# A change to a kernel

A Trainium2 kernel in raw Bass. Each change is traced through the code before it is run; then its result is given, and at the end why.

## The inputs

From the reference program:

~~~python
D_MODEL = 1024
BATCH = 1
SEQ = 512
DEPTH = 2
NORM_EPS = 1e-6
ROPE_BASE = 10000.0
RW_HEADS = 4
RW_HEAD_DIM = 64
RW_DIM = RW_HEADS * RW_HEAD_DIM
RW_DECAY_RANK = 32
RW_A_RANK = 32
RW_V_RANK = 32
RW_GATE_RANK = 64
RW_GN_EPS = 64e-5
RW_IN = 3 * RW_DIM + RW_DECAY_RANK + RW_A_RANK + RW_GATE_RANK
RET_HEADS = 4
RET_HEAD_DIM = 64
RET_DIM = RET_HEADS * RET_HEAD_DIM
RET_CHUNK = 128
RET_IN = 4 * RET_DIM
MLA_HEADS = 8
MLA_NOPE = 64
MLA_ROPE = 32
MLA_V = 64
MLA_Q_RANK = 384
MLA_KV_RANK = 256
MLA_DIM = MLA_HEADS * MLA_V
MLA_IN = MLA_Q_RANK + MLA_KV_RANK + MLA_ROPE
ATTN_BLOCK = 128
IN_DIM = RW_IN + RET_IN + MLA_IN
MIX_DIM = RW_DIM + RET_DIM + MLA_DIM
D_FF = -(-(8 * D_MODEL) // (3 * 256)) * 256
N_EVEN = (DEPTH + 1) // 2
N_ODD = DEPTH // 2
RG_WIDTH = D_MODEL
RG_HEADS = 8
RG_HEAD_DIM = RG_WIDTH // RG_HEADS
RG_CONV = 4
RG_C = 8.0
RG_CONV_LEFT = 2
SC_WIDTH = D_MODEL
SC_CONV = 3
SC_CONV_LEFT = 1
EVEN_IN = 2 * RG_WIDTH + 4 * SC_WIDTH
GLA_HEADS = 4
def setup_inputs(seed=0):
    out = dict(first_inputs(seed))
    for name, value in second_inputs(seed + 1).items():
        if name != "x":
            out[name + "_2"] = value
    return out
def setup_inputs(seed=0):
    import zlib
    import numpy as np
    out = dict(_drawn_inputs(seed))
    spreads = {}
    factors = {'rw_gn_b': 3.125,
     'rw_v0': 28.192,
     'mla_q_norm': 3.71,
     'rg_gate_b_2': 8.0,
     'rw_v1': 6.404,
     'rw_v2': 6.641}
    for name, (base, spread) in spreads.items():
        noise = np.random.default_rng([zlib.crc32(name.encode()), seed]).standard_normal(out[name].shape)
        drawn = base * np.exp(spread * noise) if base else spread * noise
        out[name] = jnp.asarray(drawn.astype(out[name].dtype))
    for name, factor in factors.items():
        out[name] = (out[name] * factor).astype(out[name].dtype)
    return out
~~~

## The kernel

This version passes the check below. Parts that the changes do not touch are left out, as marked.

~~~python
from contextlib import ExitStack
import numpy as np
import concourse.bass as bass
from concourse import mybir
ALU = mybir.AluOpType
ACT = mybir.ActivationFunctionType
F32 = mybir.dt.float32
F32R = mybir.dt.float32r
I32 = mybir.dt.int32
AX_X = mybir.AxisListType.X
P = 128
D = 1024
T = 512
NT = T // P
# ... lines 15 to 18 left out
RW_DIM = RW_H * RW_HD
# ... lines 20 to 22 left out
RW_CHUNK = 64
NC = T // RW_CHUNK
# ... lines 25 to 37 left out
SLOTS = 2
SLOT = 2048
NEG = -3.0e38
LEVELS = (2, 4, 8, 16, 32)
# ... lines 42 to 45 left out
for _l in range(DEPTH):
    for _name, _n in (("attn_norm", DT), ("mu", RW_PA), ("w0", 2), ("a0", 2), ("k_k", 2), ("k_a", 2),
                      ("r_k", 2), ("gn_w", 2), ("gn_b", 2), ("v0", 2), ("q_norm", QT), ("kv_norm", KVT),
                      ("ffn_norm", DT)):
        _par(f"{_name}{_l}", _n)
_par("final_norm", DT)
for _name, _n in (("even_pre", DT), ("even_post", DT), ("conv_w", 4 * DT), ("conv_b", DT), ("gate_b", 4 * DT),
                  ("lam", 2 * DT), ("sc_w", 3 * DT), ("odd_pre", DT), ("odd_post", DT), ("b_gate", 2 * GLA_H),
                  ("gla_norm", 2)):
    _par(_name, _n)
NPAR = sum(c for _, c in PAR.values())
CON = {}
def _con(name, n):
    CON[name] = (sum(c for _, c in CON.values()), n)
_con("ident", P)
_con("ones", P)
# ... lines 62 to 71 stand in the diff
_con("carry", T)
NCON = sum(c for _, c in CON.values())
def constants():
    c = np.zeros((P, NCON), np.float32)
    def put(name, a):
        o, n = CON[name]
        c[:, o:o + n] = a
    i = np.arange(P)
    row, col = i[:, None], i[None, :]
    same = row // RW_CHUNK == col // RW_CHUNK
    put("ident", np.eye(P))
    put("ones", 1.0)
    put("ones64", same)
    rot = np.zeros((P, P))
# ... lines 86 to 90 left out
    put("rot_ret", rot)
    rot = np.zeros((P, MLA_ROPE))
# ... lines 93 to 95 left out
        else:
            rot[MLA_NOPE + m - 16, m] = 1.0
    put("rot_mla", rot)
    put("ident_heads", np.eye(P)[:, :RW_HD] + np.eye(P)[:, RW_HD:])
    put("upper", same & (row <= col))
# ... lines 101 to 110 stand in the diff
        np.float32(10000.0) ** (-(np.float32(2) * (i % 16).astype(np.float32)) / np.float32(32)),
    ], axis=1)
    put("inv_freq", inv)
    gap = np.arange(T)[None, :] - i[:, None]
    for h in range(RET_H):
        o, _ = CON["decay"]
        gamma = 1.0 - 2.0 ** (-5.0 - h)
        c[:, o + h * T:o + (h + 1) * T] = np.where(gap >= 0, gamma ** np.maximum(gap, 0), 0.0) * 64 ** -0.5
    put("carry", (np.arange(T) % GLA_CHUNK != 0)[None, :])
# ... lines 120 to 167 left out
        return np.concatenate([cols(w, s, P) for s in starts], axis=1)
# ... lines 169 to 212 left out
    return np.concatenate([out[name].ravel() for name, _ in slab_plan()])
def pack_gates(x):
    return np.ascontiguousarray(x["rg_gate_w_2"][0].reshape(4, DT, P, P).transpose(2, 1, 0, 3).reshape(P, DT, 4 * P))
def pack_params(x):
    a = np.zeros((P, NPAR), np.float32)
    def put(name, v):
        o, n = PAR[name]
        a[:, o:o + n] = v.reshape(n, P).T
    for l in range(DEPTH):
        for name, src in (("attn_norm", "attn_norm"), ("mu", "rw_mu"), ("w0", "rw_w0"), ("a0", "rw_a0"),
                          ("k_k", "rw_k_k"), ("k_a", "rw_k_a"), ("r_k", "rw_r_k"), ("gn_w", "rw_gn_w"),
                          ("gn_b", "rw_gn_b"), ("q_norm", "mla_q_norm"), ("kv_norm", "mla_kv_norm"),
                          ("ffn_norm", "ffn_norm")):
# ... lines 226 to 258 left out
        self.sem, self.value = None, 0
    def up(self, sem):
        self.given[id(sem)] = self.given.get(id(sem), 0) + 1
        self.sem, self.value = sem, self.given[id(sem)]
        return sem
    def next(self, sem, n=1):
        self.seen[id(sem)] = self.seen.get(id(sem), 0) + n
        return self.seen[id(sem)]
def two_blocks(nc, x_in, pos_in, slabs_in, par_in, small_in, gates_in, con_in, out):
    with ExitStack() as ctx:
        def sb(name, shape, dt=F32):
            return ctx.enter_context(nc.sbuf_tensor(name, shape, dt))
        def sem(name):
            return ctx.enter_context(nc.semaphore(name))
# ... lines 273 to 299 left out
        def A(t, n=1):
            return arena[:, t:t + n, :]
# ... lines 302 to 305 left out
        def cst(name):
            o, n = CON[name]
            return con[:, o:o + n]
# ... lines 309 to 320 left out
        psum_ready, act_released, dve_released = sem("psum_ready"), sem("act_released"), sem("dve_released")
        act_done, dve_done, pool_done = sem("act_done"), sem("dve_done"), sem("pool_done")
# ... lines 323 to 349 left out
        mix_ret_ready = sem("mix_ret_ready")
# ... lines 351 to 357 left out
        lower_off_ready = sem("lower_off_ready")
        inverse_ready = sem("inverse_ready")
        end_diagonal_ready = sem("end_diagonal_ready")
        transition_ready = sem("transition_ready")
        state_ready = sem("state_ready")
        outputs_ready = sem("outputs_ready")
# ... lines 364 to 415 left out
        def finished(key):
            return book[key][0] + 1
        def bank(key):
            return banks[book[key][0] % BANKS]
        def taken(key):
            _, who, count = book[key]
            return released[who], count
        block = ctx.enter_context(nc.Block())
        @block.tensor
        def _(pe):
            cnt = Count()
            def group(key, owner):
                n = len(order)
                if n >= BANKS:
                    _, who, count = book[order[n - BANKS]]
                    pe.wait_ge(released[who], count)
                owned[owner].append(key)
                book[key] = (n, owner, len(owned[owner]))
                order.append(key)
                return banks[n % BANKS]
# ... lines 436 to 483 left out
            def token_major(out, name, j, start, stop):
                high, low = split_slab(name)
                js = slice(j * P, (j + 1) * P)
# ... lines 487 to 513 left out
            def low_rank(l, n, r):
                w = small[:, LORA + l * RW_DIM:LORA + (l + 1) * RW_DIM]
                for hp in range(2):
                    gemm(("z", l, n, hp), "act", rows, [w[r, hp * P:(hp + 1) * P]], [A(16)[r, 0, :]])
# ... lines 518 to 585 left out
            def retention(l):
# ... lines 587 to 608 left out
                for hp in range(2):
                    pe.wait_ge(*taken(("ry", l, hp)))
                    gemm(("rss", l, hp), "act", rows, [cst("ones64")], [A(41 + hp)[:, 0, :]])
            def rwkv(l):
                pe.wait_ge(bonus_product_ready, cnt.next(bonus_product_ready))
                for hp in range(2):
                    gemm(("bonus", l, hp), "dve", rows, [cst("ones64")], [A(37 + hp)[:, 0, :]])
                pe.wait_ge(scan_inputs_ready, cnt.next(scan_inputs_ready))
                pe.wait_ge(values_ready, cnt.next(values_ready))
                for n, src in enumerate((14, 33, 35, 27)):
                    if src == 27:
                        pe.wait_ge(k_carried, cnt.next(k_carried))
                    for hp in range(2):
                        b = group(("tok", l, n, hp), "act")
                        for j in range(NT):
                            mm = pe.transpose(b[:, j * P:(j + 1) * P], A(src + hp)[:, 0, j * P:(j + 1) * P],
# ... lines 625 to 703 stand in the diff
                    for c0 in range(0, NC - 1, 2):
                        j = c0 // 2
                        for hp in range(2):
                            o = j * P + hp * 64
                            for n, (left, right) in enumerate(terms):
                                for e in range(2):
                                    hd = 2 * hp + e
                                    for c in range(c0, min(c0 + 2, NC - 1)):
                                        r = slice(64 * (c % 2), 64 * (c % 2) + 64)
                                        mm = pe.matmul(ways[c % 2][64 * e:64 * e + 64, o:o + 64], tokm(left, j, hd)[r],
# ... lines 714 to 751 stand in the diff
                    bk = group(("st", l, c), "dve")
                    for hp in range(2):
                        o = hp * 64
                        for e in range(2):
                            er = slice(64 * e, 64 * e + 64)
# ... lines 757 to 776 stand in the diff
                    gemm(("yvar", l, hp), "act", rows, [cst("ones64")], [A(51 + hp)[:, 0, :]])
            pe.wait_ge(ones_loaded, 16)
            for l in range(DEPTH):
                pair(f"in{l}_r", [("pa", l, 0), ("pa", l, 1)], ["dve"] * 2, parts_step, lambda: norm_sum(("attn", l)))
                pair(f"in{l}_k", [("pa", l, 2), ("pa", l, 3)], ["dve"] * 2)
# ... lines 782 to 806 left out
                for m in range(DT // 2):
                    w = out_weights(m)
                    bk = group(("o", l, m), "dve")
# ... lines 810 to 827 left out
                            split_gemm(("up", l, 0), "dve", split_tiles(both, DT * P, DT), fn_parts, parts_step)
# ... lines 829 to 857 left out
            for m in range(2):
                w = split_tiles(split_slab(f"even_out{m}"), 0, 2 * DT)
                bk = group(("eo", m), "act")
# ... lines 861 to 913 left out
            def gla_scores(hd):
                pe.wait_ge(gla_inputs_ready, cnt.next(gla_inputs_ready))
                for d in range(2):
                    b = group(("gs", hd, d), "dve")
                    for j in range(NT):
                        js = slice(j * P, (j + 1) * P)
                        mm = pe.matmul(b[:, js], gla_t(hd, d, 2)[:, js], gla_t(hd, d, 1)[:, js], start=(j == 0), stop=(j == NT - 1))
                    mm.then_inc(psum_ready, 1)
                for d in range(2):
                    b = group(("gkt", hd, d), "act")
                    for j in range(NT):
                        js = slice(j * P, (j + 1) * P)
# ... lines 926 to 931 left out
                for steps in GLA_PARTS:
                    ways = [group(("gkv", hd, d, steps), "dve") for d in range(2)]
# ... lines 934 to 942 left out
            def gla_outputs(hd):
# ... lines 944 to 946 left out
                for eh in range(2):
                    b = group(("go", hd, eh), "act")
                    for j in range(NT):
                        js = slice(j * P, (j + 1) * P)
# ... lines 951 to 974 left out
            for m in range(DT // 2):
                w = split_tiles(split_slab(f"odd_out{m // 2}"), (m % 2) * DT * P, DT)
                bk = group(("oo", m), "act")
# ... lines 978 to 992 left out
        def _(act):
            cnt = Count()
            f = act.activation
            def copy_out(key, dst, rows=slice(0, P), n=T, scale=1.0, func=ACT.Copy):
                act.wait_ge(psum_ready, finished(key))
                b = bank(key)
                f(dst, b[rows, 0:n], func, scale=scale).then_inc(cnt.up(act_released), 1)
# ... lines 1000 to 1005 left out
            def prepare(name):
                for n in range(len(splits), min(split_index[name] + 2, len(split_slabs))):
                    slab, cols = plan[slab_index[split_slabs[n]]]
                    at = slab_index[slab]
# ... lines 1010 to 1026 left out
            for l in range(DEPTH):
# ... lines 1028 to 1064 left out
                for n in range(2):
                    act.wait_ge(psum_ready, finished(("rv", l, n)))
                    b = bank(("rv", l, n))
                    for i in range(2):
                        ins = f(A(21 + n)[:, 0, i * 256:(i + 1) * 256], b[:, i * 256:(i + 1) * 256], ACT.Copy,
                                scale=rstd_token[:, 2 * n + i:2 * n + i + 1])
                        ins.then_inc(cnt.up(act_released if i else act_done), 1)
# ... lines 1072 to 1088 left out
                for n, (dst, bias) in enumerate(((25, "w0"), (29, "a0"))):
                    for hp in range(2):
                        act.wait_ge(psum_ready, finished(("z", l, n, hp)))
                        b = bank(("z", l, n, hp))
                        f(A(dst + hp)[:, 0, :], b[:, :], ACT.Sigmoid, bias=pr(f"{bias}{l}", hp)).then_inc(cnt.up(act_released), 1)
                act.wait_ge(praw_used, cnt.next(praw_used, 3))
                for u in range(MLA_H * NT):
# ... lines 1096 to 1101 left out
                    f(A(47 + u % 3)[:, 0, 0:n], b[:, 0:n], ACT.Exp, bias=stat[:, 1, u:u + 1],
                                 scale=MLA_SCALE, accum_out=stat[:, 2, u:u + 1]).then_inc(cnt.up(act_released), 1)
# ... lines 1104 to 1119 left out
                if l:
                    for hp in range(2):
                        act.wait_ge(psum_ready, finished(("vgate", l, hp)))
                        b = bank(("vgate", l, hp))
                        f(A(hp)[:, 0, :], b[:, :], ACT.Sigmoid, bias=pr(f"v0{l}", hp)).then_inc(cnt.up(act_released), 1)
                for hp in range(2):
                    act.wait_ge(psum_ready, finished(("ry", l, hp)))
                    b = bank(("ry", l, hp))
                    f(A(39 + hp)[:, 0, :], b[:, :], ACT.Copy).then_inc(cnt.up(act_done), 1)
                    f(A(41 + hp)[:, 0, :], b[:, :], ACT.Square).then_inc(cnt.up(act_released), 1)
# ... lines 1130 to 1132 left out
                prepare(f"out{l}_0")
                for n in range(4):
                    for hp in range(2):
                        dst = A((41, 43, 45, 47)[n], 2).rearrange("p a (j d) -> p (a j) d", d=RW_DIM)
                        act.wait_ge(psum_ready, finished(("tok", l, n, hp)))
# ... lines 1138 to 1154 stand in the diff
                        dst = A(to, 2).rearrange("p a (j d) -> p (a j) d", d=RW_DIM)
                        f(dst[:, :, hp * P:(hp + 1) * P], b[:, :].rearrange("p (j d) -> p j d", d=P), ACT.Copy).then_inc(cnt.up(act_released), 1)
                for n in range(2):
                    copy_out(("Nc", l, n), A(27 + n)[:, 0, 0:(4 - n) * P], n=(4 - n) * P)
                for k in MIX_ORDER[0:4]:
# ... lines 1160 to 1168 stand in the diff
                for hp in range(2):
                    deviation(("yvar", l, hp), A(51 + hp)[:, 0, :], RW_HD, 1)
                act.wait_ge(mix_rw_ready, cnt.next(mix_rw_ready))
                for k in MIX_ORDER[6:8]:
                    high(MIX_HIGH[k], A(k)[:, 0, :])
# ... lines 1174 to 1211 left out
            def recurrence(m):
                for d in range(2):
                    for g in range(2):
# ... lines 1215 to 1218 left out
                        f(A(26 + 2 * d + g)[:, 0, :], b[:, :], ACT.Sigmoid,
                                     bias=pr("gate_b", (d * 2 + g) * DT + m)).then_inc(cnt.up(act_released), 1)
# ... lines 1221 to 1260 left out
            for m in range(DT):
                act.wait_ge(residual_ready, cnt.next(residual_ready))
                f(R(HN_HIGHS[m]), h[:, m, :], ACT.Copy, scale=pr("odd_pre", m)).then_inc(cnt.up(high_ready), 1)
# ... lines 1264 to 1284 left out
            for n in range(4):
# ... lines 1286 to 1292 left out
                for jj in range(2):
                    act.wait_ge(psum_ready, finished(("gv", n, jj)))
                    b = bank(("gv", n, jj))
                    dst = A(8 + 4 * jj, 4).rearrange("p (i a) d -> p i (a d)", i=2)
# ... lines 1297 to 1344 left out
        def _(dve):
# ... lines 1346 to 1383 left out
            def prepare(name):
                for n in range(len(splits), min(split_index[name] + 2, len(split_slabs))):
                    slab, cols = plan[slab_index[split_slabs[n]]]
                    at = slab_index[slab] % SLOTS
# ... lines 1388 to 1435 left out
            for l in range(DEPTH):
# ... lines 1437 to 1482 left out
                for m in range(RW_PA):
# ... lines 1484 to 1488 left out
                    dst = A(10 + m)[:, 0, :]
# ... lines 1490 to 1579 left out
                for hp in range(2):
                    dve.wait_ge(*taken(("z", l, 0, hp)))
                    dve.tensor_tensor_scan(A(27 + hp)[:, 0, :], cst("carry"), A(25 + hp)[:, 0, :], 0.0, MUL, ADD).then_inc(cnt.up(dve_done), 1)
                dve.wait_ge(cnt.sem, cnt.value)
                tt(A(25, 2), A(27, 2), A(25, 2), SUB).then_inc(cnt.up(decay_summed), 1)
                for u in range(MLA_H * NT + 3):
                    if u < MLA_H * NT:
# ... lines 1587 to 1590 left out
                        tt(diag, diag, cst("causal"), ADD).then_inc(cnt.up(dve_done), 1)
# ... lines 1592 to 1596 left out
                    if 0 <= w < MLA_H * NT:
# ... lines 1598 to 1602 left out
                        cp(A(50 + w % 2)[:, 0, 0:n], b[:, 0:n]).then_inc(cnt.up(dve_released), 1)
                        dve.reciprocal(stat[:, 3, w:w + 1], stat[:, 2, w:w + 1]).then_inc(cnt.up(dve_done), 1)
                    w = u - 3
                    if w >= 0:
# ... lines 1607 to 1611 left out
                        ts(A(43 + i)[:, 0, hd * 64:(hd + 1) * 64], b[:, 0:64], stat[:, 3, w:w + 1], None,
                                      MUL).then_inc(cnt.up(dve_released), 1)
# ... lines 1614 to 1647 left out
                for hp in range(2):
                    off = 0
                    for j in range(NT):
                        n = T - j * P
                        for hd in (2 * hp, 2 * hp + 1):
                            dve.wait_ge(psum_ready, finished(("rs", l, hd, j)))
                            b = bank(("rs", l, hd, j))
                            dst = flat(43 + 5 * hp, 5)[:, (hd % 2) * 1280 + off:(hd % 2) * 1280 + off + n]
                            tt(dst, b[:, 0:n], con[:, o + hd * T:o + hd * T + n], MUL).then_inc(cnt.up(dve_released), 1)
# ... lines 1657 to 1662 left out
                for hp in range(2):
# ... lines 1664 to 1666 left out
                    dve.wait_ge(cnt.sem, cnt.value)
                    tt(A(2 + hp)[:, 0, :], y, A(23 + hp)[:, 0, :], MUL).then_inc(cnt.up(mix_ret_ready if hp else dve_done), 1)
                dve.wait_ge(values_ready, cnt.next(values_ready))
                for hp in range(2):
                    dve.wait_ge(psum_ready, finished(("bonus", l, hp)))
# ... lines 1672 to 1705 stand in the diff
                    dve.wait_ge(psum_ready, finished(("G", l, 1)))
                    width = (NC - 1 + 1 - n) // 2 * P
                    tt(A(49 + n)[:, 0, 0:width], bank(("G", l, n))[:, 0:width], A(51 + n)[:, 0, 0:width],
# ... lines 1709 to 1731 stand in the diff
                    tt(new, bank(("st", l, c))[:, 0:P], A(27 + c % 2)[:, 0, c // 2 * P:(c // 2 + 1) * P],
                       ADD).then_inc(cnt.up(dve_released), 1)
                    dve.wait_ge(cnt.sem, cnt.value)
                    cp(stat[:, 0, 0:1], stat[:, 1, 0:1]).then_inc(cnt.up(state_ready), 1)
                    if c in fillers:
                        fillers[c]()
                for k in MIX_ORDER[0:6]:
                    low(k, A(k)[:, 0, :], MIX_HIGH[k])
                for hp in range(2):
# ... lines 1741 to 1743 left out
                    stt(y, b[:, :], -1.0 / RW_HD, y, MUL, ADD).then_inc(cnt.up(dve_released), 1)
# ... lines 1745 to 1760 left out
                for half in range(2):
                    for j in range(half * FH, (half + 1) * FH):
# ... lines 1763 to 1771 left out
                        tt(a, A(j % 2)[:, 0, :], b[:, :], MUL).then_inc(cnt.up(dve_released), 1)
# ... lines 1773 to 1777 left out
                    if half == 0:
                        for m in range(DT):
# ... lines 1780 to 1782 left out
                            tt(h[:, m, :], h[:, m, :], b[:, :], ADD).then_inc(cnt.up(dve_released), 1)
# ... lines 1784 to 1918 left out
            def gla_states(hd):
# ... lines 1920 to 1932 left out
                for parts in (GLA_PARTS[0:2], GLA_PARTS[2:4]):
# ... lines 1934 to 1940 left out
                    for step in sorted({step for steps in parts for step in steps}):
                        dve.wait_ge(cnt.sem, cnt.value)
                        for d in range(2):
                            c = step if d == 0 else NC - 1 - step
                            fresh, last = kv[d, step]
# ... lines 1946 to 1950 left out
                            if last:
                                ins.then_inc(cnt.up(dve_released), 1)
# ... lines 1953 to 2002 left out
        def _(pool):
            cnt = Count()
            pool.wait_ge(con_loaded, 16)
            for l in range(DEPTH):
                pool.wait_ge(krope_ready, cnt.next(krope_ready))
                pool.wait_ge(psum_ready, finished(("rv", l, 1)))
                src = A(30)[64:96]
                pool.tensor_copy(A(31, 8)[64:96], src.broadcast_to((32, 8, T))).then_inc(cnt.up(krope_spread), 1)
# ... lines 2011 to 2013 left out
                if l:
# ... lines 2015 to 2017 left out
                    pool.tensor_tensor(first, first, gate, ALU.mult).then_inc(cnt.up(pool_done), 1)
# ... lines 2019 to 2025 left out
                pool.tensor_tensor(A(12, 2), A(12, 2), A(35, 2), ALU.mult).then_inc(cnt.up(k_decayed), 1)
                pool.wait_ge(r_decayed, cnt.next(r_decayed))
                pool.wait_ge(cnt.sem, cnt.value)
                chunked = lambda t: A(t, 2).rearrange("p a (c t) -> p (a c) t", t=RW_CHUNK)
# ... lines 2030 to 2044 stand in the diff
                    eye = cst("ident_heads")[:, None, None, :].broadcast_to((P, NT, 2, RW_HD))
                    ends = decay_end[:, :, n::2].rearrange("p a j -> p j a")[:, :, :, None].broadcast_to((P, NT, 2, RW_HD))
                    pool.tensor_tensor(diagonal, eye, ends, ALU.mult).then_inc(cnt.up(end_diagonal_ready if n else pool_done), 1)
            total = A(8)[:, 0, :]
# ... lines 2049 to 2056 left out
        @block.sync
        def _(sp):
# ... lines 2059 to 2064 left out
            at = 0
            for n, (name, cols) in enumerate(plan):
# ... lines 2067 to 2072 left out
                src = slabs_in[at:at + P * cols].rearrange("(p n) -> p n", p=P)
                sp.dma_start(ring[:, n % SLOTS, 0:cols], src).then_inc(slab_loaded[n % SLOTS], 16)
# ... lines 2075 to 2109 left out
~~~

## The check

Each version is built for the chip and then run in the instruction-level simulator with its race detector on. The run must end, and the outputs must be finite and agree with the reference within bounds. A version can fail by a data race, a semaphore race, a deadlock, NaN or inf, wrong values, a read of memory that it has not written, or a refusal by the build. The simulator fills memory that was never written with NaN and refuses most reads of bytes that still belong to an earlier tile.

## Change 1, to the kernel above

~~~diff
--- before.py
+++ after.py
@@ -62,10 +62,12 @@
 _con("inv_freq", 2)
 FIRST_CON = 2 * P + 2
 for _name in ("ones64", "rot_ret", "upper", "upper_strict", "lower", "lower_strict",
-              "upper_pair", "lower_pair", "causal"):
+              "causal"):
     _con(_name, P)
+for _name in ("own_upper", "own_upper_strict", "own_upper_pair", "own_lower_pair"):
+    _con(_name, RW_CHUNK)
 for _b in LEVELS:
-    _con(f"lower_off{_b}", P)
+    _con(f"lower_off{_b}", RW_CHUNK)
 _con("ident_heads", RW_HD)
 _con("rot_mla", MLA_ROPE)
 _con("decay", RET_H * T)
@@ -101,10 +103,13 @@
     put("upper_strict", same & (row < col))
     put("lower", same & (row >= col))
     put("lower_strict", same & (row > col))
-    put("upper_pair", (row // 2 == col // 2) & (row < col))
-    put("lower_pair", (row // 2 == col // 2) & (row > col))
+    at, to = (i % RW_CHUNK)[:, None], np.arange(RW_CHUNK)[None, :]
+    put("own_upper", at <= to)
+    put("own_upper_strict", at < to)
+    put("own_upper_pair", (at // 2 == to // 2) & (at < to))
+    put("own_lower_pair", (at // 2 == to // 2) & (at > to))
     for b in LEVELS:
-        put(f"lower_off{b}", (row // (2 * b) == col // (2 * b)) & (row // b > col // b))
+        put(f"lower_off{b}", (at // (2 * b) == to // (2 * b)) & (at // b > to // b))
     put("causal", np.where(col <= row, 0.0, NEG))
     inv = np.stack([
         np.float32(10000.0) ** (-(np.float32(2) * (i % 32).astype(np.float32)) / np.float32(64)),
@@ -625,79 +630,69 @@
                                               cst("ident"))
                         mm.then_inc(psum_ready, 1)
                 Af, Bf, Kf, Rf = 33, 29, 12, 10
-                def gram(name, owner, left, right, hp):
-                    pair_of = [group((name, l, hp, e), owner) for e in range(2)]
-                    for j in range(NT):
-                        for e, b in enumerate(pair_of):
-                            r = slice(64 * e, 64 * e + 64)
-                            mm = pe.matmul(b[:, j * P:(j + 1) * P], A(left + hp)[r, 0, j * P:(j + 1) * P],
-                                           A(right + hp)[r, 0, j * P:(j + 1) * P], start=(j == 0), stop=(j == NT - 1))
-                            if j == NT - 1:
-                                mm.then_inc(psum_ready, 1)
+                def rows_of(s):
+                    return slice(64 * s, 64 * s + 64)
+                def block(hp, j):
+                    return slice(hp * 256 + j * 64, hp * 256 + j * 64 + 64)
+                def gram(name, owner, left, right):
+                    heads = [group((name, l, e), owner) for e in range(2)]
+                    for hp in range(2):
+                        for j in range(NT):
+                            for e in range(2):
+                                for s in range(2):
+                                    c = slice((2 * j + s) * 64, (2 * j + s + 1) * 64)
+                                    mm = pe.matmul(heads[e][rows_of(s), block(hp, j)], A(left + hp)[rows_of(e), 0, c],
+                                                   A(right + hp)[rows_of(e), 0, c], start=(hp == 0 and j == 0),
+                                                   stop=(hp == 1 and j == NT - 1))
+                    mm.then_inc(psum_ready, 2)
+                def blocks(name, owner, left, right):
+                    bk = group(name, owner)
+                    for hp in range(2):
+                        for j in range(NT):
+                            for s in range(2):
+                                at = (rows_of(s), 0, block(hp, j))
+                                mm = pe.matmul(bk[rows_of(s), block(hp, j)], A(left)[at], A(right)[at],
+                                               start=(hp == 0 and j == 0), stop=(hp == 1 and j == NT - 1))
+                    mm.then_inc(psum_ready, 1)
                 def tokm(t, j, hd):
                     return flat(t, 2)[:, j * RW_DIM + hd * 64:j * RW_DIM + (hd + 1) * 64]
-                for hp in range(2):
-                    gram("L", "act", Af, Bf, hp)
-                    gram("N", "dve", Bf, Af, hp)
-                    gram("M", "dve", Kf, Af, hp)
-                    if hp == 0:
-                        low_rank(l, 2, slice(64, 128))
-                    Xt, X, Lo, T1 = A(23, 2), A(21, 2), A(19, 2), A(49, 2)
-                    for n, b in enumerate(LEVELS):
-                        pe.wait_ge(lower_off_ready, cnt.next(lower_off_ready))
-                        for e in range(2):
-                            if n:
-                                pe.wait_ge(*taken(("Xt", l, hp, n - 1, e)))
-                            else:
-                                pe.wait_ge(inverse_ready, cnt.next(inverse_ready))
-                            bk = group(("T1", l, hp, n, e), "act")
-                            for j in range(NT):
-                                js = slice(j * P, (j + 1) * P)
-                                mm = pe.matmul(bk[:, js], Lo[:, e, js], Xt[:, e, js], start=(j == 0), stop=(j == 3))
-                            mm.then_inc(psum_ready, 1)
-                        for e in range(2):
-                            pe.wait_ge(*taken(("T1", l, hp, n, e)))
-                            if n:
-                                pe.wait_ge(*taken(("X", l, hp, n - 1, e)))
-                            bk = group(("Xt", l, hp, n, e), "dve")
-                            for j in range(NT):
-                                js = slice(j * P, (j + 1) * P)
-                                mm = pe.matmul(bk[:, js], X[:, e, js], T1[:, e, js], start=(j == 0), stop=(j == 3))
-                            mm.then_inc(psum_ready, 1)
-                            if n < len(LEVELS) - 1:
-                                bk = group(("X", l, hp, n, e), "dve")
-                                for j in range(NT):
-                                    js = slice(j * P, (j + 1) * P)
-                                    mm = pe.matmul(bk[:, js], T1[:, e, js], X[:, e, js], start=(j == 0), stop=(j == 3))
-                                mm.then_inc(psum_ready, 1)
-                    for e in range(2):
-                        pe.wait_ge(*taken(("Xt", l, hp, len(LEVELS) - 1, e)))
-                    bk = group(("MV", l, hp), "act")
-                    pe.wait_ge(*taken(("tok", l, 0, 1)))
+                def by_token(name, left, right, hp):
+                    bk = group((name, l, hp), "act")
                     for j in range(NT):
                         for e in range(2):
-                            js = slice(j * P, (j + 1) * P)
                             c0 = j * P + e * 64
-                            mm = pe.matmul(bk[:, c0:c0 + 64], A(51 + e)[:, 0, js], tokm(41, j, 2 * hp + e),
-                                           start=(j == 0 and e == 0), stop=(j == 3 and e == 1))
+                            for s in range(2):
+                                mm = pe.matmul(bk[rows_of(s), c0:c0 + 64], A(left + e)[rows_of(s), 0, block(hp, j)],
+                                               right(j, e)[rows_of(s)], start=(j == 0 and e == 0), stop=(j == 3 and e == 1))
                     mm.then_inc(psum_ready, 1)
-                    bk = group(("W", l, hp), "act")
-                    for j in range(NT):
-                        for e in range(2):
-                            js = slice(j * P, (j + 1) * P)
-                            c0 = j * P + e * 64
-                            mm = pe.matmul(bk[:, c0:c0 + 64], Xt[:, e, js], tokm(43, j, 2 * hp + e),
-                                           start=(j == 0 and e == 0), stop=(j == 3 and e == 1))
-                    mm.then_inc(psum_ready, 1)
-                    pe.wait_ge(*taken(("MV", l, hp)))
-                    bk = group(("U", l, hp), "act")
-                    for j in range(NT):
-                        for e in range(2):
-                            js = slice(j * P, (j + 1) * P)
-                            c0 = j * P + e * 64
-                            mm = pe.matmul(bk[:, c0:c0 + 64], Xt[:, e, js], A(35 + hp)[:, 0, c0:c0 + 64],
-                                           start=(j == 0 and e == 0), stop=(j == 3 and e == 1))
-                    mm.then_inc(psum_ready, 1)
+                gram("L", "act", Af, Bf)
+                gram("N", "dve", Bf, Af)
+                gram("M", "dve", Kf, Af)
+                low_rank(l, 2, slice(64, 128))
+                last = len(LEVELS) - 1
+                for n in range(len(LEVELS)):
+                    for e in range(2):
+                        pe.wait_ge(lower_off_ready, cnt.next(lower_off_ready))
+                        if n:
+                            pe.wait_ge(*taken(("Xt", l, n - 1, e)))
+                        else:
+                            pe.wait_ge(inverse_ready, cnt.next(inverse_ready))
+                        blocks(("T1", l, n, e), "act", 19 + e, 23 + e)
+                    for e in range(2):
+                        pe.wait_ge(*taken(("T1", l, n, e)))
+                        if n:
+                            pe.wait_ge(*taken(("X", l, n - 1, e)))
+                        blocks(("Xt", l, n, e), "dve", 21 + e, 49 + e)
+                        if n < last:
+                            blocks(("X", l, n, e), "dve", 49 + e, 21 + e)
+                    if n < 2:
+                        pe.wait_ge(*taken(("tok", l, 0, 1)))
+                        by_token("MV", 51, lambda j, e: tokm(41, j, 2 * n + e), n)
+                for e in range(2):
+                    pe.wait_ge(*taken(("Xt", l, last, e)))
+                for hp in range(2):
+                    by_token("W", 23, lambda j, e: tokm(43, j, 2 * hp + e), hp)
+                    by_token("U", 23, lambda j, e: A(35 + hp)[:, 0, j * P + e * 64:j * P + e * 64 + 64], hp)
                 state = flat(14, 3)
                 def chunk_products(name, owner, terms):
                     ways = [group((name, l, n), owner) for n in range(2)]
@@ -714,38 +709,37 @@
                                                        tokm(right, j, hd)[r], start=(c < 2 and hp == 0 and n == 0),
                                                        stop=(c + 2 >= NC - 1 and hp == 1 and n == len(terms) - 1))
                     mm.then_inc(psum_ready, 2)
-                def own_scores(name, left, hp):
-                    gram(name, "dve", left, Rf, hp)
-                def read_keys(hp):
-                    bk = group(("read", l, hp), "dve")
+                def read_keys():
+                    ways = [group(("read", l, s), "dve") for s in range(2)]
                     for e in range(2):
-                        pe.wait_ge(*taken(("RB", l, hp, e)))
-                    for j in range(NT):
-                        js = slice(j * P, (j + 1) * P)
-                        for e in range(2):
-                            mm = pe.matmul(bk[64 * e:64 * e + 64, js], tokm(25, j, 2 * hp + e), A(17 + 2 * hp + e)[:, 0, js],
-                                           start=(j == 0), stop=(j == NT - 1))
-                    mm.then_inc(psum_ready, 1)
+                        pe.wait_ge(*taken(("RB", l, e)))
+                    for hp in range(2):
+                        for j in range(NT):
+                            for s in range(2):
+                                for e in range(2):
+                                    mm = pe.matmul(ways[s][rows_of(e), block(hp, j)], tokm(25, j, 2 * hp + e)[rows_of(s)],
+                                                   A(17 + e)[rows_of(s), 0, block(hp, j)], start=(hp == 0 and j == 0),
+                                                   stop=(hp == 1 and j == NT - 1))
+                    mm.then_inc(psum_ready, 2)
                 outputs_of = []
-                def own_outputs(hp):
-                    bk = group(("y", l, hp), "act")
-                    outputs_of.append(bk)
+                def own_outputs():
+                    outputs_of.extend(group(("y", l, s), "act") for s in range(2))
                     for e in range(2):
-                        pe.wait_ge(*taken(("RK", l, hp, e)))
-                    for j in range(NT):
-                        js = slice(j * P, (j + 1) * P)
-                        for src, scores in ((31, 17), (41, 21)):
-                            for e in range(2):
-                                mm = pe.matmul(bk[64 * e:64 * e + 64, js], tokm(src, j, 2 * hp + e),
-                                               A(scores + 2 * hp + e)[:, 0, js], start=(j == 0 and src == 31), stop=False)
-                    mm.then_inc(psum_ready, 1)
+                        pe.wait_ge(*taken(("RK", l, e)))
+                    for hp in range(2):
+                        for j in range(NT):
+                            for src, scores in ((31, 17), (41, 19)):
+                                for s in range(2):
+                                    for e in range(2):
+                                        mm = pe.matmul(outputs_of[s][rows_of(e), block(hp, j)],
+                                                       tokm(src, j, 2 * hp + e)[rows_of(s)], A(scores + e)[rows_of(s), 0, block(hp, j)],
+                                                       start=(hp == 0 and j == 0 and src == 31), stop=False)
+                    mm.then_inc(psum_ready, 2)
                 pe.wait_ge(*taken(("U", l, 1)))
                 chunk_products("G", "dve", ((25, 45),))
                 chunk_products("Nc", "act", ((45, 31), (47, 41)))
-                for hp in range(2):
-                    own_scores("RB", Bf, hp)
-                fillers = {1: lambda: own_scores("RK", Kf, 0), 2: lambda: own_scores("RK", Kf, 1), 3: lambda: read_keys(0),
-                           4: lambda: read_keys(1), 5: lambda: own_outputs(0), 6: lambda: own_outputs(1)}
+                gram("RB", "dve", Bf, Rf)
+                fillers = {1: lambda: gram("RK", "dve", Kf, Rf), 3: read_keys, 5: own_outputs}
                 pe.wait_ge(transition_ready, cnt.next(transition_ready))
                 for c in range(1, NC - 1):
                     pe.wait_ge(state_ready, cnt.next(state_ready))
@@ -757,20 +751,23 @@
                             mm = pe.matmul(bk[er, o:o + 64], A(49 + c % 2)[er, 0, c // 2 * P + o:c // 2 * P + o + 64],
                                            state[er, c * P + o:c * P + o + 64], start=(hp == 0), stop=(hp == 1))
                     mm.then_inc(psum_ready, 1)
-                    fillers[c]()
+                    if c in fillers:
+                        fillers[c]()
+                for s in range(2):
+                    pe.wait_ge(*taken(("read", l, s)))
+                pe.wait_ge(psum_ready, finished(("y", l, 1)))
+                pe.wait_ge(state_ready, cnt.next(state_ready))
+                for c in range(1, NC):
+                    for hp in range(2):
+                        for e in range(2):
+                            er = rows_of(e)
+                            mm = pe.matmul(outputs_of[c % 2][er, block(hp, c // 2)], state[er, c * P + hp * 64:c * P + (hp + 1) * 64],
+                                           A(Rf + hp)[er, 0, c * 64:(c + 1) * 64], start=False,
+                                           stop=(c >= NC - 2 and hp == 1))
+                mm.then_inc(outputs_ready, 2)
                 for hp in range(2):
-                    pe.wait_ge(*taken(("read", l, hp)))
-                pe.wait_ge(state_ready, cnt.next(state_ready))
-                for hp, bk in enumerate(outputs_of):
-                    for c in range(1, NC):
-                        cs = slice(c * 64, (c + 1) * 64)
-                        for e in range(2):
-                            er = slice(64 * e, 64 * e + 64)
-                            mm = pe.matmul(bk[er, cs], state[er, c * P + hp * 64:c * P + (hp + 1) * 64],
-                                           A(Rf + hp)[er, 0, cs], start=False, stop=(c == NC - 1))
-                    mm.then_inc(outputs_ready, 1)
-                for hp in range(2):
-                    pe.wait_ge(*taken(("y", l, hp)))
+                    for s in range(2):
+                        pe.wait_ge(*taken(("y", l, s)))
                     gemm(("ymean", l, hp), "dve", rows, [cst("ones64")], [A(49 + hp)[:, 0, :]])
                 for hp in range(2):
                     pe.wait_ge(y_squares_ready, cnt.next(y_squares_ready))
@@ -1138,17 +1135,17 @@
                         b = bank(("tok", l, n, hp))
                         f(dst[:, :, hp * P:(hp + 1) * P], b[:, :].rearrange("p (j d) -> p j d", d=P),
                                      ACT.Copy).then_inc(cnt.up(act_released), 1)
+                for e in range(2):
+                    copy_out(("L", l, e), A(17 + e)[:, 0, :])
+                act.wait_ge(mix_ret_ready, cnt.next(mix_ret_ready))
+                for i in range(2):
+                    copy_out(("z", l, 2, i), A(39 + i)[:, 0, :])
+                for n in range(len(LEVELS)):
+                    for e in range(2):
+                        copy_out(("T1", l, n, e), A(49 + e)[:, 0, :])
+                    if n < 2:
+                        copy_out(("MV", l, n), A(35 + n)[:, 0, :])
                 for hp in range(2):
-                    for e in range(2):
-                        copy_out(("L", l, hp, e), A(17 + e)[:, 0, :])
-                    if hp == 0:
-                        act.wait_ge(mix_ret_ready, cnt.next(mix_ret_ready))
-                        for i in range(2):
-                            copy_out(("z", l, 2, i), A(39 + i)[:, 0, :])
-                    for n in range(len(LEVELS)):
-                        for e in range(2):
-                            copy_out(("T1", l, hp, n, e), A(49 + e)[:, 0, :])
-                    copy_out(("MV", l, hp), A(35 + hp)[:, 0, :])
                     for name, to in (("W", 25), ("U", 31)):
                         act.wait_ge(psum_ready, finished((name, l, hp)))
                         b = bank((name, l, hp))
@@ -1160,9 +1157,11 @@
                     high(MIX_HIGH[k], A(k)[:, 0, :])
                 for k in MIX_ORDER[4:6]:
                     high(MIX_HIGH[k], A(k)[:, 0, :])
-                for hp in range(2):
+                for s in range(2):
                     act.wait_ge(outputs_ready, cnt.next(outputs_ready))
-                    copy_out(("y", l, hp), A(49 + hp)[:, 0, :])
+                    b = bank(("y", l, s))
+                    dst = A(49, 2).rearrange("p h (j s t) -> p (h j) s t", s=2, t=RW_CHUNK)
+                    f(dst[:, :, s, :], b[:, :].rearrange("p (j t) -> p j t", t=RW_CHUNK), ACT.Copy).then_inc(cnt.up(act_released), 1)
                 for hp in range(2):
                     act.wait_ge(*taken(("ymean", l, hp)))
                     f(A(51 + hp)[:, 0, :], A(49 + hp)[:, 0, :], ACT.Square).then_inc(cnt.up(y_squares_ready), 1)
@@ -1672,34 +1671,33 @@
                     b = bank(("bonus", l, hp))
                     tt(A(37 + hp)[:, 0, :], b[:, :], v_(hp), MUL).then_inc(cnt.up(dve_released), 1)
                 prepare(f"out{l}_0")
-                def bc(name):
-                    return cst(name)[:, None, :].broadcast_to((P, NT, P))
-                def four(ap):
-                    return ap.rearrange("p (j t) -> p j t", t=P)
-                for hp in range(2):
-                    Xt, X = A(23, 2), A(21, 2)
+                def own(name):
+                    return cst(name)[:, None, :].broadcast_to((P, NC, RW_CHUNK))
+                def eight(ap):
+                    return ap.rearrange("p (j t) -> p j t", t=RW_CHUNK)
+                Xt, X = A(23, 2), A(21, 2)
+                for e in range(2):
+                    dve.wait_ge(psum_ready, finished(("N", l, 1)))
+                    b = bank(("N", l, e))
+                    tt(eight(Xt[:, e, :]), eight(b[:, :]), own("own_upper_pair"), MUL).then_inc(cnt.up(dve_released), 1)
+                    dve.wait_ge(*taken(("L", l, e)))
+                    tt(eight(X[:, e, :]), eight(A(17 + e)[:, 0, :]), own("own_lower_pair"), MUL).then_inc(cnt.up(dve_done), 1)
+                dve.wait_ge(cnt.sem, cnt.value)
+                for e in range(2):
+                    tt(eight(X[:, e, :]), eight(X[:, e, :]), own("ident_heads"), ADD).then_inc(cnt.up(dve_done), 1)
+                    tt(eight(Xt[:, e, :]), eight(Xt[:, e, :]), own("ident_heads"), ADD).then_inc(cnt.up(inverse_ready), 1)
+                for e in range(2):
+                    dve.wait_ge(psum_ready, finished(("M", l, 1)))
+                    b = bank(("M", l, e))
+                    tt(eight(A(51 + e)[:, 0, :]), eight(b[:, :]), own("own_upper_strict"), MUL).then_inc(cnt.up(dve_released), 1)
+                for n in range(len(LEVELS)):
                     for e in range(2):
-                        dve.wait_ge(psum_ready, finished(("N", l, hp, e)))
-                        b = bank(("N", l, hp, e))
-                        tt(four(Xt[:, e, :]), four(b[:, :]), bc("upper_pair"), MUL).then_inc(cnt.up(dve_released), 1)
-                        dve.wait_ge(*taken(("L", l, hp, e)))
-                        tt(four(X[:, e, :]), four(A(17 + e)[:, 0, :]), bc("lower_pair"), MUL).then_inc(cnt.up(dve_done), 1)
-                    dve.wait_ge(cnt.sem, cnt.value)
-                    for e in range(2):
-                        tt(four(X[:, e, :]), four(X[:, e, :]), bc("ident"), ADD).then_inc(cnt.up(dve_done), 1)
-                        tt(four(Xt[:, e, :]), four(Xt[:, e, :]), bc("ident"), ADD).then_inc(cnt.up(inverse_ready), 1)
-                    for e in range(2):
-                        dve.wait_ge(psum_ready, finished(("M", l, hp, e)))
-                        b = bank(("M", l, hp, e))
-                        tt(four(A(51 + e)[:, 0, :]), four(b[:, :]), bc("upper_strict"), MUL).then_inc(cnt.up(dve_released), 1)
-                    for n in range(len(LEVELS)):
-                        for e in range(2):
-                            for which, M in (("Xt", Xt), ("X", X))[:1 if n == len(LEVELS) - 1 else 2]:
-                                if n:
-                                    dve.wait_ge(*taken((which, l, hp, n - 1, e)))
-                                dve.wait_ge(psum_ready, finished((which, l, hp, n, e)))
-                                b = bank((which, l, hp, n, e))
-                                tt(M[:, e, :], M[:, e, :], b[:, :], ADD).then_inc(cnt.up(dve_released), 1)
+                        for which, M in (("Xt", Xt), ("X", X))[:1 if n == len(LEVELS) - 1 else 2]:
+                            if n:
+                                dve.wait_ge(*taken((which, l, n - 1, e)))
+                            dve.wait_ge(psum_ready, finished((which, l, n, e)))
+                            b = bank((which, l, n, e))
+                            tt(M[:, e, :], M[:, e, :], b[:, :], ADD).then_inc(cnt.up(dve_released), 1)
                 state = flat(14, 3)
                 dve.wait_ge(end_diagonal_ready, cnt.next(end_diagonal_ready))
                 for n in range(2):
@@ -1709,23 +1707,21 @@
                        ADD).then_inc(cnt.up(dve_released), 1)
                 dve.wait_ge(cnt.sem, cnt.value)
                 cp(stat[:, 0, 0:1], stat[:, 1, 0:1]).then_inc(cnt.up(transition_ready), 1)
-                def own_scores(name, hp):
-                    to = {"RB": 17, "RK": 21}[name]
+                def own_scores(name, to):
                     for e in range(2):
-                        dve.wait_ge(psum_ready, finished((name, l, hp, e)))
-                        b = bank((name, l, hp, e))
-                        tt(four(A(to + 2 * hp + e)[:, 0, :]), four(b[:, :]), bc("upper"), MUL).then_inc(cnt.up(dve_released), 1)
-                def read_keys(hp):
-                    dve.wait_ge(psum_ready, finished(("read", l, hp)))
-                    r = A(10 + hp)[:, 0, :]
-                    tt(r, r, bank(("read", l, hp))[:, :], ADD).then_inc(cnt.up(dve_released), 1)
-                fillers = {1: lambda: own_scores("RK", 0), 2: lambda: own_scores("RK", 1), 3: lambda: read_keys(0),
-                           4: lambda: read_keys(1)}
+                        dve.wait_ge(psum_ready, finished((name, l, 1)))
+                        b = bank((name, l, e))
+                        tt(eight(A(to + e)[:, 0, :]), eight(b[:, :]), own("own_upper"), MUL).then_inc(cnt.up(dve_released), 1)
+                def read_keys():
+                    r = A(10, 2).rearrange("p h (j s t) -> p (h j) s t", s=2, t=RW_CHUNK)
+                    for s in range(2):
+                        dve.wait_ge(psum_ready, finished(("read", l, 1)))
+                        tt(r[:, :, s, :], r[:, :, s, :], eight(bank(("read", l, s))[:, :]), ADD).then_inc(cnt.up(dve_released), 1)
+                fillers = {1: lambda: own_scores("RK", 19), 3: read_keys}
                 for n in range(2):
                     dve.wait_ge(*taken(("Nc", l, n)))
                 cp(state[:, P:2 * P], A(27)[:, 0, 0:P]).then_inc(cnt.up(state_ready), 1)
-                for hp in range(2):
-                    own_scores("RB", hp)
+                own_scores("RB", 17)
                 for c in range(1, NC - 1):
                     dve.wait_ge(psum_ready, finished(("st", l, c)))
                     new = state[:, (c + 1) * P:(c + 2) * P]
@@ -2030,15 +2026,16 @@
                 end = decay_end[:, :, :].rearrange("p a c -> p (a c)")[:, :, None].broadcast_to((P, 2 * NC, RW_CHUNK))
                 pool.tensor_tensor(chunked(27), chunked(12), end, ALU.mult).then_inc(cnt.up(k_carried), 1)
                 pool.wait_ge(cnt.sem, cnt.value)
-                for hp in range(2):
-                    pool.wait_ge(*taken(("L", l, hp, 1)))
-                    for n, b in enumerate(LEVELS):
+                for n, b in enumerate(LEVELS):
+                    mask = cst(f"lower_off{b}")[:, None, :].broadcast_to((P, NC, RW_CHUNK))
+                    for e in range(2):
                         if n:
-                            pool.wait_ge(psum_ready, finished(("T1", l, hp, n - 1, 1)))
-                        mask = cst(f"lower_off{b}")[:, None, :].broadcast_to((P, 2 * NT, P))
-                        pool.tensor_tensor(A(19, 2).rearrange("p e (j t) -> p (e j) t", t=P),
-                                                  A(17, 2).rearrange("p e (j t) -> p (e j) t", t=P), mask,
-                                                  ALU.mult).then_inc(cnt.up(lower_off_ready), 1)
+                            pool.wait_ge(psum_ready, finished(("T1", l, n - 1, e)))
+                        else:
+                            pool.wait_ge(*taken(("L", l, e)))
+                        pool.tensor_tensor(A(19 + e)[:, 0, :].rearrange("p (j t) -> p j t", t=RW_CHUNK),
+                                           A(17 + e)[:, 0, :].rearrange("p (j t) -> p j t", t=RW_CHUNK), mask,
+                                           ALU.mult).then_inc(cnt.up(lower_off_ready), 1)
                 pool.wait_ge(psum_ready, finished(("MV", l, 1)))
                 for n in range(2):
                     diagonal = A(51 + n)[:, 0, :].rearrange("p (j a d) -> p j a d", a=2, d=RW_HD)
~~~

### Trace

**Step 1. Hunks in order.**
- Constants: `upper_pair` and `lower_pair` go. Four `own_*` masks and five `lower_off*` masks become 64 columns wide.
- PE grams: L, N and M each use one bank per head parity e for both hp. The layout is `[64*s+a, hp*256+j*64+b]`.
- PE levels: one run instead of two. MV moves to levels 0 and 1, and W and U come after the levels.
- PE scores: `read` and `y` use one bank per token half s. RB goes to tiles 17-18 and RK to 19-20. `outputs_ready` rises by 2.
- ACT: the copies are reordered, and y is scattered into tiles 49-50.
- DVE: 8x64 views, `own(...)` masks, one inverse.
- Pool: one Lo mask per (n, e), so 10 increments of `lower_off_ready` per layer.

**Step 2. Constants.** `at` is 128x1 and `to` is 1x64, so each mask is 128x64 and fits `c[:, o:o+64]`. `ident_heads` is `eye[:, :64] + eye[:, 64:]`, an identity in each 64-row half. In gram L the stationary operand is Af, so the partition is the A token and the mask is lower. N and M put the A token in the columns, so theirs are upper. `own_lower_pair`, `own_upper_pair` and `own_upper_strict` match. `NC` = 8, so `(P, 8, 64)` covers 512. `NCON` falls by 7*128 - 9*64 = 320 columns, so space shrinks.

**Step 3. Do different row tiles meet in one bank?** The Trainium skill says that two TensorE writes from different row tiles into one bank x quadrant collide, while different quadrants may be used together.
- gram: `heads[e]` takes only row tile e.
- `blocks` and `by_token`: row tile s writes partitions of half s, so the quadrants are disjoint. The unchanged `st` loop has the same shape (`bk[er]` from `state[er]`).
- `read_keys` and `own_outputs`: bank s takes only row tile s.
- Final state loop: `outputs_of[c % 2][er, ...]` from `state[er]`. Bank 0, upper half, was written by row tile 0 and is now written by row tile 1. `pe.wait_ge(psum_ready, finished(("y", l, 1)))` stands between them, and that increment is on the last matmul of `own_outputs`.

**Step 4. Accumulation bits.** In gram, `start` holds at hp=0, j=0 for s=0 and s=1, once per bank and half. Later blocks find clear bits and overwrite. In `own_outputs` the start is at hp=0, j=0, src=31 for each (s, e). src=41 then adds to the same columns. Block (0,1) with src=31 overwrites and src=41 adds. The final loop adds for c=1 (bank 1, block 0), c=2 (bank 0, block 1), up to c=7 (bank 1, block 3). Chunk 0 correctly gets no state. The `stop` cases c=6 and c=7 cover both banks.

**Step 5. psum_ready counts.** gram opens indices n and n+1, then adds 2 on the last matmul. `finished` of e=1 is n+2, and e=0 asks n+1, which is met at the same time. `read` and `y` also open two and add two. No group is left without its increment.

**Step 6. Release order.** PE's act-owned order is L0, L1, z0, z1, T1(0,0), T1(0,1), MV0, T1(1,*), MV1, T1(2..4), W0, U0, W1, U1, Nc, y0, y1. ACT's loops give the same list. The DVE order is N0, N1, M0, M1, then Xt, X per e, then G, RB, st1, RK, st2, st3, read, st4 and on. `fillers` at c=1 and c=3 agrees on both engines.

**Step 7. MV moved early: is masked M in tiles 51-52 written first?** Formerly the wait on the last Xt covered this. `inverse_ready` comes before the M multiplies, so it does not. Number the groups from L0=0: N0=2, M0=4, M1=5, z=6,7, T1=8,9, Xt00=10, X00=11, Xt01=12, X01=13, MV0=14. `group` waits for the release of `order[n - BANKS]`. The BANKS value is in a left-out line, but PSUM has eight banks. With eight, Xt01 waits for M0 and X01 for M1, both on `dve_released`. Fewer banks wait for later groups still. The multiplies into `A(51 + e)` carry those increments, so MV0 reads finished data.

**Step 8. The removed wait `taken(("MV", l, hp))` before U.** U reads `A(35 + hp)`. ACT releases T1(4,e) after MV1, and PE waits `taken(("T1", l, n, e))` at n=4 before Xt. The higher count implies both MV copies, and tok 43 for W as well. The wait on tok 41 stays before MV.

**Step 9. MV copies overwrite tiles 35-36 sooner.** The tok n=2 transposes precede them on PE. Pool's `k_decayed` read precedes `k_carried`, which PE awaited before tok n=3. No printed later reader needs the old data.

**Step 10. Pool and Lo.** First trips: (0,0) waits for L0 taken and (0,1) for L1. Trip (1,0) waits for `finished(("T1", l, 0, 0))`, so PE has finished reading tile 19. The last is (4,1). There are ten increments against ten `cnt.next` calls. Pool then waits for MV1 before writing the diagonals into 51-52, whose only readers, MV0 and MV1, are done.

**Step 11. X, Xt and T1 reuse.** T1 at level n+1 follows all Xt and X products of level n in PE order, so ACT's rewrite of 49-50 is safe. DVE updates X[e] after X's own psum increment, and Xt[e] is not read by that product. PE waits for Xt before T1 and for X before Xt. `inverse_ready` has two increments and two waits.

**Step 12. Score tiles.** RB overwrites 17-18 after G, when all Lo masks are consumed. RK overwrites 19-20 after the last T1. DVE modifies R only after `finished(("read", l, 1))`, which lies behind both RB and RK on PE. `own_outputs` waits for RK, whose count lies after RB.

**Step 13. Deadlock.** From W0=w: RB0 is w+8 and waits for W0, RK1 waits for G0, read0 for Nc1, read1 for RB0, y0 and y1 for RK, and st6 for st2. Each release needs only earlier PE work. `state_ready` has 7 increments and 7 waits.

**Step 14. y copy.** `outputs_ready` rises by 2, and ACT waits for 1 and 2. The destination `(h j) s t` merges at stride 128 (4*128 = 512), and block hp*4+j of bank s lands on chunk 2j+s. ymean waits for both halves in each hp. Each DVE tt has at most one PSUM input, and Pool touches SBUF only.

**Step 15. Weighing.** No fault has appeared. The riskiest access is MV0's read of tiles 51-52, closed by the release wait in `group` at X01. The reuse of the y banks by other row tiles is closed by the explicit wait on y1. The forecast is a pass, with a small remainder for lines that are left out.

Verdict before the run: it passes the check (chance of passing: 86 in 100).

### Result

The version passed the check. It also gave the right result on a Trainium2 chip.

## Why change 1 passed

A near version failed with a data race:

~~~text
PsumBankConflict: PSUM bank conflict (core 0): PE WRITE(bank5) and the earlier PE WRITE(bank5) both use PSUM bank 5, partitions 0-31, and nothing orders them: the earlier instruction is PE instruction #1814 and engine PE is only synchronized with PE instructions through #1751. PSUM collision: two Tensor Engine matmuls from different row tiles (stationary operands at SBUF partitions 64 and 0, tiling mode 64x64) write the same PSUM bank quadrant (partitions 0-63 and 0-63) without ordering. The PE array runs different row tiles of one tiling mode concurrently; on trn2 this is NRT error 1004 (PSUM_COLLISION) at 4 or more fp32 columns per matmul and silently wrong sums at 1-2 columns.
[cut]
~~~

From that version to this one (the hunks that bear on the fault; one other is left out):

~~~diff
--- before.py
+++ after.py
@@ -723,23 +723,22 @@
                     mm.then_inc(psum_ready, 2)
                 outputs_of = []
-                def own_outputs(hp):
-                    if hp == 0:
-                        outputs_of.extend(group(("y", l, s), "act") for s in range(2))
-                        for e in range(2):
-                            pe.wait_ge(*taken(("RK", l, e)))
-                    for j in range(NT):
-                        for src, scores in ((31, 17), (41, 19)):
-                            for s in range(2):
-                                for e in range(2):
-                                    mm = pe.matmul(outputs_of[s][rows_of(e), block(hp, j)], tokm(src, j, 2 * hp + e)[rows_of(s)],
-                                                   A(scores + e)[rows_of(s), 0, block(hp, j)],
-                                                   start=(hp == 0 and j == 0 and src == 31), stop=False)
-                    if hp:
-                        mm.then_inc(psum_ready, 2)
+                def own_outputs():
+                    outputs_of.extend(group(("y", l, s), "act") for s in range(2))
+                    for e in range(2):
+                        pe.wait_ge(*taken(("RK", l, e)))
+                    for hp in range(2):
+                        for j in range(NT):
+                            for src, scores in ((31, 17), (41, 19)):
+                                for s in range(2):
+                                    for e in range(2):
+                                        mm = pe.matmul(outputs_of[s][rows_of(e), block(hp, j)],
+                                                       tokm(src, j, 2 * hp + e)[rows_of(s)], A(scores + e)[rows_of(s), 0, block(hp, j)],
+                                                       start=(hp == 0 and j == 0 and src == 31), stop=False)
+                    mm.then_inc(psum_ready, 2)
                 pe.wait_ge(*taken(("U", l, 1)))
                 chunk_products("G", "dve", ((25, 45),))
                 chunk_products("Nc", "act", ((45, 31), (47, 41)))
                 gram("RB", "dve", Bf, Rf)
-                fillers = {1: lambda: gram("RK", "dve", Kf, Rf), 3: read_keys}
+                fillers = {1: lambda: gram("RK", "dve", Kf, Rf), 3: read_keys, 5: own_outputs}
                 pe.wait_ge(transition_ready, cnt.next(transition_ready))
                 for c in range(1, NC - 1):
@@ -755,8 +754,7 @@
                     if c in fillers:
                         fillers[c]()
-                for hp in range(2):
-                    own_outputs(hp)
                 for s in range(2):
                     pe.wait_ge(*taken(("read", l, s)))
+                pe.wait_ge(psum_ready, finished(("y", l, 1)))
                 pe.wait_ge(state_ready, cnt.next(state_ready))
                 for c in range(1, NC):
~~~

The place most likely to break is the reuse of the two `y` banks. `own_outputs` keeps `outputs_of[s]` on one row tile, `tokm(...)[rows_of(s)]`, for both output halves. The final state loop writes `outputs_of[c % 2][er, ...]` from `state[er]`, so the row tile there follows e. Where e differs from s, a second row tile enters a bank half that the first one wrote.

The rule comes from the PSUM skill page and from the message: different row tiles may not write one bank quadrant at the same time, and software must order them.

`pe.wait_ge(psum_ready, finished(("y", l, 1)))` does so. The increment it waits for sits on the last matmul of `own_outputs`.

The near version lacked that line and ran `own_outputs(hp)` after the `st` loop, directly before the final waits. Those waits cover the `read` groups, issued earlier on PE, and `state_ready`. Neither covers the `y` matmuls. Its message gives stationary starts 64 and 0 with outputs on partitions 0-63 for both. The likely pair is s=1, e=0 in `own_outputs` against an odd c, e=0 in the final loop. The repair also moves `own_outputs` ahead of `st6`. DVE raises the last `state_ready` only after `finished(("st", l, 6))`, a `psum_ready` count behind both `y` groups, so by the printed code the final `state_ready` wait now covers the `y` matmuls too. The explicit wait states the order directly, and the run does not separate the two.

The trace in hindsight. The forecast was right. Step 3 decided it: it found the change of row tile in the `y` banks and quoted the wait that closes it. The recounts agree: 320 constant columns saved, X01 as group 13 behind M1 as group 5, ten `lower_off_ready` increments, seven `state_ready` increments and waits.

Step 7 took eight banks for `BANKS`, whose line is left out, and steps 7 and 13 rest on that value. The passing run agrees with the ordering of MV0 after the M masks and shows no deadlock, but does not print the bank count. Step 15 ranked MV0's read above the `y` reuse; the near run shows the latter breaking, while MV0 without its protection was not run.

To carry over. When a PSUM bank is accumulated in two phases of one tiling mode whose stationary operands start at different partitions, check each bank half for a change of row tile, and find an explicit PE drain or a PE wait that covers the first phase's last matmul, directly or through another engine, before the second phase writes.
